# A change to a kernel

A Trainium2 kernel in Tile for eight cores. Each change is traced through the code before it is run; then its result is given, and at the end why.

## The inputs

From the reference program:

~~~python
D_MODEL = 1024
BATCH = 1
SEQ = 512
DEPTH = 1
CHUNK = 64
Q_BLOCK = 128
EPS = 1e-6
SB_HEADS = 8
SB_HEAD_DIM = 64
SB_WIDTH = SB_HEADS * SB_HEAD_DIM
MLA_HEADS = 8
MLA_NOPE_DIM = 64
MLA_ROPE_DIM = 32
MLA_V_DIM = 64
MLA_Q_LORA = 384
MLA_KV_LORA = 256
MLA_QK_DIM = MLA_NOPE_DIM + MLA_ROPE_DIM
MLA_WIDTH = MLA_HEADS * MLA_V_DIM
ROPE_THETA = 10000.0
N_BRANCH = 2
IN_SPLIT_SIZES = (SB_WIDTH, SB_WIDTH, SB_WIDTH, SB_WIDTH,
                  MLA_Q_LORA, MLA_KV_LORA, MLA_ROPE_DIM, MLA_WIDTH,
                  N_BRANCH * D_MODEL)
IN_COLS = sum(IN_SPLIT_SIZES)
DEPTH_2 = 2
N_MIXERS = 2
N_HEADS = 16
HEAD_DIM = D_MODEL // N_HEADS
CONV_WIDTH = 3
D_FF = 4 * D_MODEL
PLE_DIM = 256
N_ATTN = (DEPTH_2 + 1) // 2
N_CONV = DEPTH_2 // 2
RMS_EPS = 1e-6
NEG_INF = -1e30
_drawn_inputs = setup_float32
def setup_float32(seed=0):
    out = dict(first_inputs(seed))
    for name, value in second_inputs(seed + 1).items():
        if name != "x":
            out[name + "_2"] = value
    return out
def setup_float32(seed=0):
    import zlib
    import numpy as np
    out = dict(_drawn_inputs(seed))
    spreads = {}
    factors = {'norm_in_g': 8.0, 'b_gate': 5.283, 'q_norm_g': 8.0, 'kv_norm_g': 8.0, 'norm_f_g': 4.138}
    for name, (base, spread) in spreads.items():
        noise = np.random.default_rng([zlib.crc32(name.encode()), seed]).standard_normal(out[name].shape)
        drawn = base * np.exp(spread * noise) if base else spread * noise
        out[name] = __import__('jax').numpy.asarray(drawn.astype(out[name].dtype))
    for name, factor in factors.items():
        out[name] = (out[name] * factor).astype(out[name].dtype)
    return out
def setup_inputs():
    return {k: jnp.asarray(v).astype(jnp.bfloat16) for k, v in setup_float32(0).items()}
~~~

## The kernel

This version passes the check below. Parts that the changes do not touch are left out, as marked.

~~~python
import numpy as np
import ml_dtypes
import concourse.bass as bass
import concourse.tile as tile
from concourse import mybir
bf = mybir.dt.bfloat16
f16 = mybir.dt.float16
f32 = mybir.dt.float32
AF = mybir.ActivationFunctionType
ALU = mybir.AluOpType
AX = mybir.AxisListType
ALL = ("core_a", "core_b", "hbm")
EPS = 1e-6
BIG = -1e30
def input_shard_spec():
    return {
        "x": (None, ALL, None),
        "p_2": (None, None, ALL, None),
        "conv_w_2": (None, None, ALL),
        "w_q_up": (None, None, ALL),
        "w_kv_up": (None, None, ALL),
        "w_mlp_up_2": (None, None, ALL),
        "w_mlp_down_2": (None, ALL, None),
    }
def _const_table():
    i = np.arange(128)
    r, c = i[:, None], i[None, :]
    ident = (r == c).astype(np.float32)
    ntri = -(r > c).astype(np.float32)
    ntrii = -(r >= c).astype(np.float32)
    sbmask = np.where(r >= c, BIG, 0.0)
    triinc = (r <= c).astype(np.float32)
    mla1 = np.where((r < 64) & (c >= 64), BIG, 0.0)
    mla2 = mla1.T
    fox1 = np.where(c > r, BIG, 0.0)
    fox2 = np.where(r > c, BIG, 0.0)
    sela = np.where((r == 0) | (r == 2), 1.0, 0.0) + 0.0 * c
# ... lines 38 to 40 left out
def _rope_table():
    half = 16
    inv = (10000.0 ** (-np.arange(half, dtype=np.float32) / half)).astype(np.float32)
    ang = np.arange(512, dtype=np.float32)[None, :] * inv[:, None]
    cos, sin = np.cos(ang), np.sin(ang)
    return np.concatenate([cos, cos, -sin, sin], axis=0).astype(np.float32)
def kernel(tc, ins, outs):
    nc = tc.nc
    groups = [list(range(8))]
    NSEM = 40
    DEPTH = 4
    const_dram = nc.inline_tensor(_const_table(), "consttab")
    rope_dram = nc.inline_tensor(_rope_table(), "ropetab")
    with (
# ... lines 55 to 57 left out
        tc.sbuf_pool(name="work", bufs=1) as work,
        tc.psum_pool(name="psb", bufs=7) as psb,
        tc.psum_pool(name="psw", bufs=1) as psw,
    ):
        nc.scalar.preload_act_table_set("natural_log_exp_and_others")
        pid = nc.sync.partition_id()
        loads = []
        gate = [None]
        SYNC = mybir.DependencyInfo(mybir.DependencyClass.Sync, mybir.DependencyReason.DATA)
        def load(out, in_):
            d = nc.sync.dma_start(out=out, in_=in_)
            if len(loads) >= DEPTH:
                tc.add_manual_dep(d.ins, loads[-DEPTH].ins.name, SYNC, reason="load depth")
            if gate[0] is not None:
                tc.add_manual_dep(d.ins, gate[0].name, SYNC, reason="load window")
                gate[0] = None
            loads.append(d)
            return d
        def kload(t, view, n, step=1, cols=slice(None)):
            for k in range(0, n, step):
                load(t[:, k:k + step, cols], view[:, k:k + step, :])
        def kview(w):
            return w.rearrange("(k p) c -> p k c", p=128)
        hTT = one.tile([128, 8, 512], f16, name="hTT")
        hT = [hTT[:, 2 * c:2 * c + 2] for c in range(4)]
        loraT = one.tile([128, 6, 512], f16, name="loraT")
        oR = one.tile([128, 8, 64], bf, name="oR")
        gR = one.tile([128, 2, 8, 64], f16, name="gR")
        yR = one.tile([128, 8, 64], bf, name="yR")
        o2R = one.tile([128, 8, 64], bf, name="o2R")
# ... lines 88 to 91 left out
        x_tm = one.tile([64, 1024], bf, name="x_tm", tag="xtm")
        ct = one.tile([128, 1408], bf, name="ct")
        ident, ntri, ntrii, triinc, sbmask, mla1, mla2, fox1, fox2, sela, selb = [
            ct[:, 128 * i:128 * (i + 1)] for i in range(11)]
        gr0 = one.tile([8, 128], bf, name="gr0")
        gr = one.tile([109, 128], bf, name="gr")
        sr = one.tile([5, 128], bf, name="sr")
        rope = one.tile([128, 512], f32, name="rope", tag="rope")
        ropek = one.tile([128, 64], f32, name="ropek")
        w_in = kview(ins["w_in"][0])
        wlora = wbig.tile([128, 8, 1024], bf, name="wlora", tag="w")
        wg = wlora[:, :, 704:960]
        whead = one.tile([128, 8, 320], bf, name="whead")
        wq = one.tile([128, 3, 128], bf, name="wq")
        wqv = kview(ins["w_q_up"][0])
        wkv = one.tile([128, 2, 128], bf, name="wkv")
        wai = kview(ins["w_attn_in_2"][0])
        wat = one.tile([128, 8, 386], bf, name="wat")
        bfg = one.tile([128, 2], bf, name="bfg")
        p_tm = one.tile([64, 2, 256], bf, name="p_tm", tag="ptm")
        wci = one.tile([128, 8, 384], bf, name="wci")
        wci_v = kview(ins["w_conv_in_2"][0])
        wup, wdn, wpp, wpg = [None] * 2, [None] * 2, [None] * 2, [None] * 2
        def wslot(nm):
            return wbig.tile([128, 8, 1024], bf, name=nm, tag="w")
        nc.sync.dma_start(out=x_tm[:], in_=ins["x"][0])
        nc.sync.dma_start(out=ct[:, 0:128], in_=const_dram[:, 0:128])
        nc.sync.dma_start(out=gr0[:], in_=ins["norm_in_g"][0].rearrange("(k c) -> k c", c=128))
        nc.scalar.dma_start(out=gr[8:104], in_=ins["norm_g_2"].rearrange("l n (k c) -> (l n k) c", c=128))
        nc.scalar.dma_start(out=gr[104:107], in_=ins["q_norm_g"][0].rearrange("(k c) -> k c", c=128))
        nc.scalar.dma_start(out=gr[107:109], in_=ins["kv_norm_g"][0].rearrange("(k c) -> k c", c=128))
        nc.scalar.dma_start(out=gr[0:8], in_=ins["norm_f_g"].rearrange("(k c) -> k c", c=128))
        def lhead(i):
            base, j = ((0, 0), (512, 1), (1024, 4), (1536, 2), (2720, 3))[i]
            load(whead[:, :, 64 * j:64 * j + 64], w_in[:, :, bass.ds(pid * 64 + base, 64)])
        lhead(0)
        lhead(1)
        for c in range(4):
            load(wlora[:, 2 * c:2 * c + 2, 0:672], w_in[:, 2 * c:2 * c + 2, 2048:2720])
        load(ropek[64:128, :], rope_dram[:, bass.ds(pid * 64, 64)])
        def loads0():
            load(ct[:, 128:1408], const_dram[:, 128:1408])
            load(wq[:, :, 0:96], wqv)
            load(wq[:, :, 96:112], wqv[:, :, 80:96])
            load(wq[:, :, 112:128], wqv[:, :, 64:80])
            load(wkv[:], kview(ins["w_kv_up"][0]))
            lhead(3)
            lhead(4)
            load(rope[64:128, :], rope_dram[:, :])
            load(sr[0:2], ins["b_gate"][0].rearrange("(m c) -> m c", m=2)[:, bass.ds(pid * 128, 128)])
            load(sr[2:5], ins["conv_w_2"][0])
            lhead(2)
        def loads1():
            for i in range(2):
                load(wg[:, :, 128 * i:128 * i + 128], w_in[:, :, bass.ds(pid * 128 + 3232 + 1024 * i, 128)])
            wo, wout = wslot("wo"), wslot("wout")
            for c in range(4):
                for h, nm in ((0, "w_o_sb"), (64, "w_o_mla")):
                    load(wo[h:h + 64, 2 * c:2 * c + 2, :], ins[nm][0].rearrange("(r p) c -> p r c", p=64)[:, 2 * c:2 * c + 2, :])
            kload(wout, kview(ins["w_out"][0]), 8)
            load(p_tm[:], ins["p_2"][:, 0].rearrange("l t c -> t l c"))
            return wo, wout
        def loads2():
            for i in (2, 0, 1):
                load(wat[:, :, 128 * i:128 * i + 128], wai[:, :, bass.ds(pid * 128 + 1024 * i, 128)])
                if i == 2:
                    load(wat[:, :, 384:386], wai[:, :, bass.ds(pid * 2 + 3072, 2)])
                    load(bfg[:], ins["b_forget_2"][0:1, bass.ds(pid * 2, 2)].to_broadcast([128, 2]))
            wao = wslot("wao")
            kload(wao, kview(ins["w_attn_out_2"][0]), 8)
            return wao
        def mlp_loads(l):
            wup[l] = wmlp.tile([128, 8, 512], bf, name=f"wup{l}", tag="up")
            wdn[l] = wmlp.tile([128, 4, 1024], bf, name=f"wdn{l}", tag="dn")
            kload(wup[l], kview(ins["w_mlp_up_2"][l]), 8, 2)
            kload(wdn[l], kview(ins["w_mlp_down_2"][l]), 4)
        def ple_loads(l):
            wpp[l] = wmlp.tile([128, 2, 1024], bf, name=f"wpp{l}", tag="pp")
            kload(wpp[l], kview(ins["w_ple_proj_2"][l]), 2)
            wpg[l] = wslot(f"wpg{l}")
            kload(wpg[l], kview(ins["w_ple_gate_2"][l]), 8)
        def conv_loads():
            for i in (1, 2, 0):
                load(wci[:, :, 128 * i:128 * i + 128], wci_v[:, :, bass.ds(pid * 128 + 1024 * i, 128)])
            wco = wslot("wco")
            kload(wco, kview(ins["w_conv_out_2"][0]), 8)
            return wco
        ones = one.tile([128, 128], bf, name="ones")
        nones = one.tile([128, 128], bf, name="nones")
        epsc = one.tile([128, 1], f32, name="epsc")
        wrm = one.tile([128, 512], bf, name="wrm")
# ... lines 183 to 185 left out
        dummy = psw.tile([128, 512], f32, name="dummy")
        def warm(n):
            for _ in range(n):
                nc.tensor.matmul(dummy[:], wrm[:, 0:128], wrm[:], start=True, stop=True)
        def bank(nm, shape=(128, 512), dt=f32):
            return psb.tile(list(shape), dt, name=nm, tag="b")
        def small(nm, shape=(128, 64), dt=f32):
            return psb.tile(list(shape), dt, name=nm, tag="b")
        def act(out, in_, fn, **kw):
            return nc.scalar.activation(out, in_, fn, **kw)
        V = nc.vector
        G0 = one.tile([128, 8], f32, name="G0")
        G = one.tile([128, 109], f32, name="G")
        cw = one.tile([128, 5], f32, name="cw")
        def gvec(i):
            return G0[:] if i == 0 else G[:, 8 * i - 8:8 * i]
        def bcast_t(g, n=64):
            return g.unsqueeze(2).to_broadcast([128, g.shape[1], n])
        def bcast_k(v, k=8):
            return v.unsqueeze(1).to_broadcast([128, k, v.shape[1]])
        def wt(nm, dt=f32, shape=(128, 8, 64), tag=None, bufs=2):
            return work.tile(list(shape), dt, name=nm, tag=tag or f"t{dt}_{shape}", bufs=bufs)
        def var(sq, n=8, off=0, nm="var"):
            ps = small(nm)
            for k in range(n):
                nc.tensor.matmul(ps[:], ones[:], sq[:, off + k, :], start=k == 0, stop=k == n - 1)
            return ps
        def lnv(ps, n, nm="lnv"):
            l = wt(nm, shape=(128, 64), tag="row", bufs=6)
            act(l[:], ps[:], AF.Ln, scale=1.0 / n, bias=epsc[:])
            return l
        def expo(l, s, nm="inv"):
            o = wt(nm, shape=(128, 64), tag="row", bufs=6)
            inv_ins.append(act(o[:], l[:], AF.Exp, scale=s).ins)
            return o
        inv_ins = []
        def dense(w, h, nm):
            ps = [bank(f"{nm}{i}", (128, 4, 64)) for i in range(2)]
            for m in range(8):
                for k in range(8):
                    nc.tensor.matmul(ps[m // 4][:, m % 4, :], w[:, k, 128 * m:128 * m + 128], h[:, k, :],
                                     start=k == 0, stop=k == 7)
            return ps
        E = mybir.EngineType
# ... lines 230 to 232 left out
        ):
            semi = [0]
            mm = nc.tensor.matmul
            def allgather(dst, src, pat=None):
                if pat is None:
                    pat = "R p k t -> S p k R t"
                    dst = dst.rearrange("p k (r t) -> p k r t", r=8)
                s = cc.sems[semi[0]]
                semi[0] += 1
                inc = cc.remote_dma_broadcast_einops(dst, src, remote_sem=s, repeat=pat)
                cc.wait_inc(s, inc, acquire=[dst])
            def alltoall(dst, src, pat="R p S f -> S p R f"):
                s = cc.sems[semi[0]]
                semi[0] += 1
                inc = cc.remote_dma_broadcast_einops(dst, src, remote_sem=s, rearrange=pat)
                cc.wait_inc(s, inc, acquire=[dst])
            def mul_gather(dst, src, inv):
                for c in range(4):
                    sl = slice(2 * c, 2 * c + 2)
                    V.tensor_tensor(out=dst[:, sl, :], in0=src[:, sl, :], in1=bcast_k(inv[:], 2), op=ALU.mult)
                    allgather(hT[c], dst[:, sl, :])
            def hk(k):
                return hT[k // 2][:, k % 2, :]
            def hblk(k, j):
                return hT[k // 2][:, k % 2, 128 * j:128 * j + 128]
            H2 = (slice(0, 4), slice(4, 8))
            def resid_norm(x, m, g, g2, nm, w=(2, 6)):
# ... lines 260 to 277 left out
                for h in H2:
                    V.tensor_tensor(out=t2[:, h, :], in0=xo[:, h, :], in1=bcast_t(g2[:, h]), op=ALU.mult)
                inv2 = expo(lnv(var(sq2), 1024), -0.5)
                return xo, t2, inv2
            warm(6)
            xT = small("xT", (128, 8, 64), bf)
            for k in range(8):
                nc.tensor.transpose(xT[:, k, :], x_tm[:, 128 * k:128 * k + 128], ident[0:64, 0:64])
            gp0 = small("gp0", (128, 8), bf)
            nc.tensor.transpose(gp0[:], gr0[:, :], ident[0:8, 0:8])
            sq0 = wt("sq0", bf, tag="sq")
            act(sq0[:], xT[:], AF.Square)
            V.tensor_copy(out=G0[:], in_=gp0[:])
            xs = wt("xs0", tag="xs")
            V.tensor_copy(out=xs[:], in_=xT[:])
            xg = wt("xg0", tag="tn")
            V.tensor_tensor(out=xg[:], in0=xs[:], in1=bcast_t(gvec(0)), op=ALU.mult)
            warm(1)
            inv0 = expo(lnv(var(sq0), 1024), -0.5)
            warm(4)
            h_own = one.tile([128, 8, 64], f16, name="h_own")
            mul_gather(h_own, xg, inv0)
            gate[0] = inv_ins[-1]
            loads0()
            W1 = loads1()
            warm(2)
            PM = nc.gpsimd.memset
            qsb, ksb, qm, km, qA, qB, kf = [
                work.tile([128, 512], f16, name=n, tag="qk", bufs=7) for n in ("qsb", "ksb", "qm", "km", "qA", "qB", "kf")]
            vsb, vm, vA, vB = [work.tile([128, 4, 128], f16, name=n, tag="vv", bufs=4) for n in ("vsb", "vm", "vA", "vB")]
            lora_own = one.tile([128, 6, 64], f16, name="lora_own")
            nones_, crow = nones, one.tile([128, 512], bf, name="crow_s")
# ... lines 310 to 312 left out
            PM(nones[:], -1.0)
            act(wlora[:, :, 672:688], wlora[:, :, 656:672], AF.Copy)
            act(wlora[:, :, 688:704], wlora[:, :, 640:656], AF.Copy)
            gps = small("gps", (128, 109), bf)
            nc.tensor.transpose(gps[:], gr[:, :], ident[0:109, 0:109])
            V.tensor_copy(out=G[:], in_=gps[:])
            cps = bank("cps", (128, 6, 64))
            for m in range(5):
                for k in range(8):
                    mm(cps[:, m, :], wlora[:, k, 128 * m:128 * m + 128], h_own[:, k, :], start=k == 0, stop=k == 7)
            for k in range(8):
                mm(cps[64:128, 5, :], wlora[:, k, 640:704], h_own[:, k, :], start=k == 0, stop=k == 7)
            sqc = wt("sqc", bf, shape=(128, 5, 64), tag="sq")
            act(sqc[:], cps[:, 0:5, :], AF.Square)
            cg = wt("cg", shape=(128, 5, 64), tag="tn")
            V.tensor_tensor(out=cg[:], in0=cps[:, 0:5, :], in1=bcast_t(G[:, 104:109]), op=ALU.mult)
            vq, vk = var(sqc, 3, 0), var(sqc, 2, 3)
            lq, lk = lnv(vq, 384), lnv(vk, 256)
            ivq, ivk = expo(lq, -0.5), expo(lk, -0.5)
            kr = wt("kr", shape=(128, 64), tag="kr", bufs=1)
            V.tensor_tensor(out=kr[64:128], in0=cps[64:128, 5, :], in1=ropek[64:128], op=ALU.mult)
            V.tensor_tensor(out=lora_own[64:96, 5, :], in0=kr[64:96], in1=kr[96:128], op=ALU.add)
            V.tensor_tensor(out=lora_own[:, 0:3, :], in0=cg[:, 0:3, :], in1=bcast_k(ivq[:], 3), op=ALU.mult)
            V.tensor_tensor(out=lora_own[:, 3:5, :], in0=cg[:, 3:5, :], in1=bcast_k(ivk[:], 2), op=ALU.mult)
            allgather(loraT[:], lora_own[:])
            PM(qm[96:128], 0.0)
            PM(km[96:128], 0.0)
            PM(vsb[:, :, 64:128], 0.0)
            PM(vm[:, :, 0:64], 1.0)
            PM(qA[64:128], 0.0)
            PM(qB[0:64], 0.0)
# ... lines 344 to 346 left out
            wgf = one.tile([128, 8, 128], bf, name="wgf", tag="xtm")
            g2f = one.tile([128, 8], f32, name="g2f")
            dcw = one.tile([128, 3, 128], bf, name="dcw")
# ... lines 350 to 358 left out
            SO = {1: 0, 3: 384, 2: 512, 0: 768}
            SW = {i: 512 - 128 * i for i in range(4)}
            mn = one.tile([128, 1280], f16, name="mn", tag="A0")
            rl = one.tile([128, 1280], f16, name="rl", tag="A1")
            nz = one.tile([128, 1280], f16, name="nz", tag="A2")
            wT = one.tile([128, 1280], f16, name="wT", tag="A3")
            SG = (((1, 3), 0, 512), ((2,), 512, 256), ((0,), 768, 512))
            zs = {}
            for blocks, base, width in SG:
                z = zs[base] = bank(f"z{blocks[0]}", (128, width))
                for i in blocks:
                    o = SO[i] - base
                    mm(z[:, o:o + SW[i]], ksb[:, 128 * i:128 * i + 128], qsb[:, 128 * i:512], start=True, stop=False)
                    mm(z[:, o:o + 128], ident, sbmask, start=False, stop=True)
            def split(base, width):
                z, sl = zs[base], slice(base, base + width)
                V.tensor_scalar(out=mn[:, sl], in0=z[:], scalar1=-60000.0, scalar2=0.0, op0=ALU.max, op1=ALU.min)
                V.tensor_scalar(out=rl[:, sl], in0=z[:], scalar1=60000.0, scalar2=0.0, op0=ALU.min, op1=ALU.max)
                V.tensor_tensor(out=nz[:, sl], in0=mn[:, sl], in1=rl[:, sl], op=ALU.subtract)
            def spexp(base, width):
                act(nz[:, base:base + width], nz[:, base:base + width], AF.Exp)
                act(nz[:, base:base + width], nz[:, base:base + width], AF.Ln, bias=1.0)
            SC = 96.0 ** -0.5
            qps = bank("qps")
# ... lines 383 to 388 left out
            for k in range(8):
                mm(gtps[:], whead[:, k, 128:256], hk(k), start=k == 0, stop=k == 7)
            split(0, 512)
            split(512, 256)
            act(qm[0:64], qps[0:64], AF.Copy, scale=SC)
            act(km[0:64], kps[0:64], AF.Copy)
            spexp(0, 512)
            spexp(512, 256)
            V.tensor_copy(out=km[64:96], in_=loraT[64:96, 5, :])
            rt = wt("rt", shape=(128, 512), tag="sba", bufs=2)
            V.scalar_tensor_tensor(out=rt[64:128], in0=qps[64:128], scalar=SC, in1=rope[64:128], op0=ALU.mult, op1=ALU.mult)
            V.tensor_tensor(out=qm[64:96], in0=rt[64:96], in1=rt[96:128], op=ALU.add)
            split(768, 512)
            spexp(768, 512)
            class Softmax:
                def __init__(self, q, k, v, mask1, mask2, nm, extra=None, bias=None):
                    self.__dict__.update(q=q, k=k, v=v, mask1=mask1, mask2=mask2, nm=nm, extra=extra, bias=bias)
                    self.mx = one.tile([128, 4], f32, name="mx" + nm)
                    self.dg = work.tile([128, 4, 128], bf, name="dg" + nm, tag="dg", bufs=2)
                    self.z, self.P = [None] * 4, [None] * 4
                def p1(self, i):
                    W = 128 * (i + 1)
                    z = self.z[i] = bank(f"zq{self.nm}{i}", (128, W))
                    mm(z[:], self.q[:, 128 * i:W], self.k[:, 0:W], start=True, stop=False)
                    mm(z[:, W - 128:W], ident, self.mask1, start=False, stop=self.extra is None)
                def p1x(self, i):
                    if self.extra is not None:
                        mm(self.z[i][:], self.extra[0], self.extra[1][:, 0:128 * (i + 1)], start=False, stop=True)
                def mxdg(self, i):
                    V.reduce_max(self.mx[:, i:i + 1], self.z[i][:], axis=AX.X)
                    V.tensor_scalar(out=self.dg[:, i, :], in0=ident, scalar1=self.mx[:, i:i + 1], scalar2=-1.0,
                                    op0=ALU.mult, op1=ALU.mult)
                def p2(self, j):
                    W = 512 - 128 * j
                    z = bank(f"zk{self.nm}{j}", (128, W))
                    mm(z[:], self.k[:, 128 * j:128 * j + 128], self.q[:, 128 * j:512], start=True, stop=False)
                    mm(z[:, 0:128], ident, self.mask2, start=False, stop=False)
                    mm(z[:].rearrange("p (i t) -> p i t", t=128), ones[:], self.dg[:, j:4, :], start=False, stop=True)
                    self.P[j] = wt(f"P{self.nm}{j}", f16, shape=(128, W), tag="P", bufs=4)
                    if self.bias is None:
                        act(self.P[j][:], z[:], AF.Exp)
                    else:
                        act(self.P[j][:], z[:], AF.Exp, bias=self.bias[j])
                def pv(self):
                    self.o = bank("op" + self.nm)
                    for j in range(4):
                        mm(self.o[:, 128 * j:512], self.v[:, j, :], self.P[j][:], start=j == 0, stop=j == 3)
            M = Softmax(qm, km, vm, mla1, mla2, "m")
            lw = {}
            def lw_static(blocks, base, width):
                lw[base] = bank(f"lw{blocks[0]}", (128, width))
                sl = slice(base, base + width)
                mm(lw[base][:], ident, mn[:, sl], start=True, stop=False)
                mm(lw[base][:], ntri, rl[:, sl], start=False, stop=False)
                for i in blocks:
                    o, W = SO[i] - base, SW[i]
                    for j in range(3, i, -1):
                        mm(lw[base][:, o + 128 * (j - i):o + W], nones[:], rl[:, SO[j]:SO[j] + SW[j]], start=False, stop=False)
            def lw_dyn(blocks, base, width):
                for i in blocks:
                    o, W = SO[i] - base, SW[i]
                    for j in range(3, i, -1):
                        mm(lw[base][:, o + 128 * (j - i):o + W], nones[:], nz[:, SO[j]:SO[j] + SW[j]], start=False, stop=False)
                mm(lw[base][:], ntrii, nz[:, base:base + width], start=False, stop=True)
                act(wT[:, base:base + width], lw[base][:], AF.Exp)
            sil = one.tile([128, 512], f32, name="sil")
            sa = wt("sasil", shape=(128, 512), tag="sba", bufs=2)
            V.tensor_scalar_max(sil[:], gtps[:], -80.0)
            for i in range(4):
                M.p1(i)
                M.mxdg(i)
            vv = bank("vv", (128, 8, 64))
            vps, vmps = vv[:, 0:4, :], vv[:, 4:8, :]
            for j in range(4):
                for k in range(8):
                    mm(vps[:, j, :], hblk(k, j), whead[:, k, 256:320], start=k == 0, stop=k == 7)
            for j in range(4):
                for k in range(2):
                    mm(vmps[:, j, :], loraT[:, 3 + k, 128 * j:128 * j + 128], wkv[:, k, 64:128], start=k == 0, stop=k == 1)
            lw_static(*SG[0])
            act(vsb[:, :, 0:64], vps, AF.Copy)
            act(vm[:, :, 64:128], vmps, AF.Copy)
            lw_static(*SG[1])
            lw_dyn(*SG[1])
            lw_dyn(*SG[0])
            act(sa[:], sil[:], AF.Exp, scale=-1.0)
            act(sa[:], sa[:], AF.Ln, bias=1.0)
            act(sa[:], sa[:], AF.Exp, scale=-1.0)
            V.tensor_tensor(out=sil[:], in0=sil[:], in1=sa[:], op=ALU.mult)
            lw_static(*SG[2])
            gl = one.tile([128, 2, 8, 64], f16, name="gl")
            bcw = small("bcw", (128, 5), bf)
            nc.tensor.transpose(bcw[:], sr[:, :], ident[0:5, 0:5])
            V.tensor_copy(out=cw[:], in_=bcw[:])
            ga = one.tile([128, 2, 8, 64], f16, name="ga")
            def branch_gate(i):
                ps = bank(f"gl{i}")
                for k in range(8):
                    mm(ps[:], wg[:, k, 128 * i:128 * i + 128], hk(k), start=k == 0, stop=k == 7)
                act(gl[:, i].rearrange("p s t -> p (s t)"), ps[:], AF.Identity, bias=cw[:, i:i + 1])
                alltoall(gR[:, i], gl[:, i])
            for j in range(4):
                M.p2(j)
            lw_dyn(*SG[2])
            osb = bank("osb")
            for i in range(4):
                mm(osb[:, 128 * i:512], vsb[:, i, :], wT[:, SO[i]:SO[i] + SW[i]], start=i == 0, stop=i == 3)
            o_cat = one.tile([128, 8, 64], bf, name="o_cat")
            V.tensor_tensor(out=o_cat[0:64].rearrange("p s t -> p (s t)"), in0=osb[0:64], in1=sil[0:64], op=ALU.mult)
            M.pv()
            rd = work.tile([128, 512], f32, name="rd", tag="rd", bufs=2)
            act(rd[64:128], M.o[0:64], AF.Ln)
            act(rd[64:128], rd[64:128], AF.Exp, scale=-1.0)
            V.tensor_tensor(out=sil[64:128], in0=M.o[64:128], in1=sil[64:128], op=ALU.mult)
            V.tensor_tensor(out=o_cat[64:128].rearrange("p s t -> p (s t)"), in0=sil[64:128], in1=rd[64:128], op=ALU.mult)
            alltoall(oR[:], o_cat[:])
            branch_gate(0)
            branch_gate(1)
            for k in range(8):
                nc.gpsimd.tensor_scalar_mul(wgf[:, k, :], ones[:], g2f[:, k:k + 1])
            wo, wout = W1
            ys = bank("ys", (128, 8, 64))
            ym = bank("ym", (128, 8, 64))
            for m in range(8):
                for r in range(8):
                    mm(ys[:, m, :], wo[0:64, r, 128 * m:128 * m + 128], oR[0:64, r, :], start=r == 0, stop=r == 7)
                    i_ = mm(ym[:, m, :], wo[64:128, r, 128 * m:128 * m + 128], oR[64:128, r, :], start=r == 0, stop=r == 7)
                    if m == 0 and r == 0:
                        gate[0] = i_.ins
                        W2 = loads2()
            mg = []
            for i, yp in enumerate((ys, ym)):
                V.tensor_scalar_max(gR[:, i], gR[:, i], -80.0)
                gx = wt(f"gx{i}", tag="sba", shape=(128, 512))
                gv = gx[:].rearrange("p (r t) -> p r t", r=8)
                act(gv, gR[:, i], AF.Exp, scale=-1.0)
                act(gx[:], gx[:], AF.Ln, bias=1.0)
                act(ga[:, i], gv, AF.Exp, scale=-1.0)
                mg.append(wt(f"m{i}", f16, tag="hn"))
                V.tensor_tensor(out=mg[i][:], in0=yp[:], in1=ga[:, i], op=ALU.mult)
            warm(4)
            mer = wt("mer", bf, tag="sq")
            V.tensor_add(mer[:], mg[0][:], mg[1][:])
            yo = dense(wout, mer, "yo")
            x1, xf, xfa = wt("x1", tag="xs"), wt("xf", tag="tn"), wt("xfa", tag="tu")
            sq1 = wt("sq1", bf, tag="sq")
            for h in H2:
# ... lines 536 to 550 left out
            V.tensor_tensor(out=xfa[:], in0=xf[:], in1=bcast_t(gvec(2)), op=ALU.mult)
            warm(4)
            mul_gather(wt("ha0", f16, tag="hn"), xfa, inva)
            warm(8)
            xs = wt("xsb", tag="xs")
            V.tensor_tensor(out=xs[:], in0=xf[:], in1=bcast_k(invf[:]), op=ALU.mult)
            wao = W2
            vps = [bank(f"fv{jj}", (128, 2, 130)) for jj in range(2)]
            qps, kps = bank("fq"), bank("fk")
            def fqk(c):
                for k in (2 * c, 2 * c + 1):
                    if k == 2:
                        gate[0] = mm(kps[:], wat[:, k, 128:256], hk(k), start=k == 0, stop=k == 7).ins
                        mm(qps[:], wat[:, k, 0:128], hk(k), start=k == 0, stop=k == 7)
                        continue
                    mm(qps[:], wat[:, k, 0:128], hk(k), start=k == 0, stop=k == 7)
                    mm(kps[:], wat[:, k, 128:256], hk(k), start=k == 0, stop=k == 7)
            fqk(0)
            fqk(1)
            for j in range(4):
                for k in range(8):
                    mm(vps[j // 2][:, j % 2, :], hblk(k, j), wat[:, k, 256:386], start=k == 0, stop=k == 7)
            fqk(2)
            fqk(3)
            mlp_loads(0)
            ple_loads(0)
            fl = one.tile([128, 4, 2], f32, name="fl")
            for jj in range(2):
                V.tensor_tensor(out=fl[:, 2 * jj:2 * jj + 2, :], in0=vps[jj][:, :, 128:130],
                                in1=bfg[:].unsqueeze(1).to_broadcast([128, 2, 2]), op=ALU.add)
            fa = one.tile([128, 4, 2], f32, name="fa")
            lf = one.tile([128, 4, 2], f32, name="lf")
# ... lines 583 to 586 left out
            lfh = one.tile([128, 2, 4, 2], bf, name="lfh")
# ... lines 588 to 600 left out
            negc = one.tile([128, 4, 2], f32, name="negc")
            V.tensor_scalar_mul(negc[:], cps2[:], -1.0)
            chl = one.tile([128, 4, 4], bf, name="chl")
# ... lines 604 to 607 left out
            FA = Softmax(qA, kf, vA, fox1, fox2, "f0", (sela, crow), [negc[:, j, 0:1] for j in range(4)])
            FB = Softmax(qB, kf, vB, fox1, fox2, "f1", (selb, crow), [negc[:, j, 1:2] for j in range(4)])
# ... lines 610 to 627 left out
            o2 = one.tile([128, 8, 64], bf, name="o2")
            rf = [work.tile([128, 512], f32, name=f"rf{i}", tag="rd", bufs=2) for i in range(2)]
# ... lines 630 to 636 left out
            V.tensor_tensor(out=o2[lo].rearrange("p s t -> p (s t)"), in0=FA.o[lo], in1=rf[0][lo], op=ALU.mult)
            FB.pv()
            act(rf[1][hi], FB.o[lo], AF.Ln)
            act(rf[1][hi], rf[1][hi], AF.Exp, scale=-1.0)
            V.tensor_tensor(out=o2[hi].rearrange("p s t -> p (s t)"), in0=FB.o[hi], in1=rf[1][hi], op=ALU.mult)
            alltoall(o2R[:], o2[:])
            for j in range(3):
                nc.gpsimd.tensor_scalar_mul(dcw[:, j, :], ident, cw[:, 2 + j:3 + j])
            pT = [one.tile([128, 2, 64], bf, name=f"pT{l}") for l in range(2)]
            for l in range(2):
# ... lines 647 to 653 left out
            def mlp_ple(xs, t2, inv2, l, after_up, after_ple, gnext):
# ... lines 655 to 658 left out
                u = [one.tile([128, 1280], bf, name=f"u{m}_{l}", tag=f"A{m}")[:, 0:512] for m in range(4)]
# ... lines 660 to 691 left out
                def reduce(c):
                    o = 2 * c % 4
                    for r in range(8):
                        mm(fsum[c // 2][:, o:o + 2, :], ident, fR[c][:, r, :, :], start=r == 0, stop=r == 7)
# ... lines 696 to 722 left out
            def up0(i):
                gate[0] = i
                W3.append(conv_loads())
            def ple0():
                gate[0] = inv_ins[-1]
                mlp_loads(1)
# ... lines 729 to 733 left out
            zx = one.tile([128, 514], bf, name="zx", tag="rope")
# ... lines 735 to 758 left out
            ob = one.tile([128, 512], bf, name="ob", tag="ptm")
# ... lines 760 to 773 left out
~~~

## The check

Each version is built for the chip and then run in the instruction-level simulator with its race detector on. The run must end, and the outputs must be finite and agree with the reference within bounds. A version can fail by a data race, a semaphore race, a deadlock, NaN or inf, wrong values, a read of memory that it has not written, or a refusal by the build. The simulator fills memory that was never written with NaN and refuses most reads of bytes that still belong to an earlier tile. Tile gives a tile its slot at its first write; tiles of one tag take their slots in the order in which the code first writes them, while other ready work may be reordered; a deadlock over slots is found when the kernel is built.

## Change 1, to the kernel above

~~~diff
--- before.py
+++ after.py
@@ -28,7 +28,7 @@
     ident = (r == c).astype(np.float32)
     ntri = -(r > c).astype(np.float32)
     ntrii = -(r >= c).astype(np.float32)
-    sbmask = np.where(r >= c, BIG, 0.0)
+    sbmask = np.where(r >= c, -30000.0, 0.0)
     triinc = (r <= c).astype(np.float32)
     mla1 = np.where((r < 64) & (c >= 64), BIG, 0.0)
     mla2 = mla1.T
@@ -60,12 +60,13 @@
         tc.psum_pool(name="psw", bufs=1) as psw,
     ):
         nc.scalar.preload_act_table_set("natural_log_exp_and_others")
-        pid = nc.sync.partition_id()
         loads = []
         gate = [None]
         SYNC = mybir.DependencyInfo(mybir.DependencyClass.Sync, mybir.DependencyReason.DATA)
-        def load(out, in_):
+        def load(out, in_, tiny=False):
             d = nc.sync.dma_start(out=out, in_=in_)
+            if tiny:
+                return d
             if len(loads) >= DEPTH:
                 tc.add_manual_dep(d.ins, loads[-DEPTH].ins.name, SYNC, reason="load depth")
             if gate[0] is not None:
@@ -94,7 +95,8 @@
         ident, ntri, ntrii, triinc, sbmask, mla1, mla2, fox1, fox2, sela, selb = [
             ct[:, 128 * i:128 * (i + 1)] for i in range(11)]
         gr0 = one.tile([8, 128], bf, name="gr0")
-        gr = one.tile([109, 128], bf, name="gr")
+        gr = one.tile([104, 128], bf, name="gr")
+        grc = one.tile([5, 128], bf, name="grc")
         sr = one.tile([5, 128], bf, name="sr")
         rope = one.tile([128, 512], f32, name="rope", tag="rope")
         ropek = one.tile([128, 64], f32, name="ropek")
@@ -115,31 +117,28 @@
         def wslot(nm):
             return wbig.tile([128, 8, 1024], bf, name=nm, tag="w")
         nc.sync.dma_start(out=x_tm[:], in_=ins["x"][0])
-        nc.sync.dma_start(out=ct[:, 0:128], in_=const_dram[:, 0:128])
-        nc.sync.dma_start(out=gr0[:], in_=ins["norm_in_g"][0].rearrange("(k c) -> k c", c=128))
-        nc.scalar.dma_start(out=gr[8:104], in_=ins["norm_g_2"].rearrange("l n (k c) -> (l n k) c", c=128))
-        nc.scalar.dma_start(out=gr[104:107], in_=ins["q_norm_g"][0].rearrange("(k c) -> k c", c=128))
-        nc.scalar.dma_start(out=gr[107:109], in_=ins["kv_norm_g"][0].rearrange("(k c) -> k c", c=128))
-        nc.scalar.dma_start(out=gr[0:8], in_=ins["norm_f_g"].rearrange("(k c) -> k c", c=128))
+        nc.scalar.dma_start(out=ct[:, 0:128], in_=const_dram[:, 0:128])
+        nc.scalar.dma_start(out=gr0[:], in_=ins["norm_in_g"][0].rearrange("(k c) -> k c", c=128))
+        nc.scalar.dma_start(out=grc[0:3], in_=ins["q_norm_g"][0].rearrange("(k c) -> k c", c=128))
+        nc.scalar.dma_start(out=grc[3:5], in_=ins["kv_norm_g"][0].rearrange("(k c) -> k c", c=128))
+        def gain_loads():
+            nc.scalar.dma_start(out=gr[8:104], in_=ins["norm_g_2"].rearrange("l n (k c) -> (l n k) c", c=128))
+            nc.scalar.dma_start(out=gr[0:8], in_=ins["norm_f_g"].rearrange("(k c) -> k c", c=128))
         def lhead(i):
             base, j = ((0, 0), (512, 1), (1024, 4), (1536, 2), (2720, 3))[i]
             load(whead[:, :, 64 * j:64 * j + 64], w_in[:, :, bass.ds(pid * 64 + base, 64)])
-        lhead(0)
-        lhead(1)
         for c in range(4):
             load(wlora[:, 2 * c:2 * c + 2, 0:672], w_in[:, 2 * c:2 * c + 2, 2048:2720])
+        pid = nc.sync.partition_id()
         load(ropek[64:128, :], rope_dram[:, bass.ds(pid * 64, 64)])
         def loads0():
-            load(ct[:, 128:1408], const_dram[:, 128:1408])
             load(wq[:, :, 0:96], wqv)
-            load(wq[:, :, 96:112], wqv[:, :, 80:96])
-            load(wq[:, :, 112:128], wqv[:, :, 64:80])
             load(wkv[:], kview(ins["w_kv_up"][0]))
+            load(rope[64:128, :], rope_dram[:, :])
             lhead(3)
             lhead(4)
-            load(rope[64:128, :], rope_dram[:, :])
-            load(sr[0:2], ins["b_gate"][0].rearrange("(m c) -> m c", m=2)[:, bass.ds(pid * 128, 128)])
-            load(sr[2:5], ins["conv_w_2"][0])
+            load(sr[0:2], ins["b_gate"][0].rearrange("(m c) -> m c", m=2)[:, bass.ds(pid * 128, 128)], tiny=True)
+            load(sr[2:5], ins["conv_w_2"][0], tiny=True)
             lhead(2)
         def loads1():
             for i in range(2):
@@ -148,15 +147,19 @@
             for c in range(4):
                 for h, nm in ((0, "w_o_sb"), (64, "w_o_mla")):
                     load(wo[h:h + 64, 2 * c:2 * c + 2, :], ins[nm][0].rearrange("(r p) c -> p r c", p=64)[:, 2 * c:2 * c + 2, :])
-            kload(wout, kview(ins["w_out"][0]), 8)
+            kload(wout, kview(ins["w_out"][0])[:, 0:5], 5)
+            return wo, wout
+        def loads1b(wout):
+            for k in range(5, 8):
+                load(wout[:, k:k + 1], kview(ins["w_out"][0])[:, k:k + 1])
             load(p_tm[:], ins["p_2"][:, 0].rearrange("l t c -> t l c"))
-            return wo, wout
         def loads2():
             for i in (2, 0, 1):
                 load(wat[:, :, 128 * i:128 * i + 128], wai[:, :, bass.ds(pid * 128 + 1024 * i, 128)])
                 if i == 2:
                     load(wat[:, :, 384:386], wai[:, :, bass.ds(pid * 2 + 3072, 2)])
-                    load(bfg[:], ins["b_forget_2"][0:1, bass.ds(pid * 2, 2)].to_broadcast([128, 2]))
+                    load(bfg[:], ins["b_forget_2"][0:1, bass.ds(pid * 2, 2)].to_broadcast([128, 2]), tiny=True)
+        def wao_loads():
             wao = wslot("wao")
             kload(wao, kview(ins["w_attn_out_2"][0]), 8)
             return wao
@@ -195,7 +198,8 @@
             return nc.scalar.activation(out, in_, fn, **kw)
         V = nc.vector
         G0 = one.tile([128, 8], f32, name="G0")
-        G = one.tile([128, 109], f32, name="G")
+        Gc = one.tile([128, 5], f32, name="Gc")
+        G = one.tile([128, 104], f32, name="G")
         cw = one.tile([128, 5], f32, name="cw")
         def gvec(i):
             return G0[:] if i == 0 else G[:, 8 * i - 8:8 * i]
@@ -279,7 +283,7 @@
                     V.tensor_tensor(out=t2[:, h, :], in0=xo[:, h, :], in1=bcast_t(g2[:, h]), op=ALU.mult)
                 inv2 = expo(lnv(var(sq2), 1024), -0.5)
                 return xo, t2, inv2
-            warm(6)
+            warm(5)
             xT = small("xT", (128, 8, 64), bf)
             for k in range(8):
                 nc.tensor.transpose(xT[:, k, :], x_tm[:, 128 * k:128 * k + 128], ident[0:64, 0:64])
@@ -288,18 +292,20 @@
             sq0 = wt("sq0", bf, tag="sq")
             act(sq0[:], xT[:], AF.Square)
             V.tensor_copy(out=G0[:], in_=gp0[:])
-            xs = wt("xs0", tag="xs")
-            V.tensor_copy(out=xs[:], in_=xT[:])
             xg = wt("xg0", tag="tn")
-            V.tensor_tensor(out=xg[:], in0=xs[:], in1=bcast_t(gvec(0)), op=ALU.mult)
+            V.tensor_tensor(out=xg[:], in0=xT[:], in1=bcast_t(gvec(0)), op=ALU.mult)
             warm(1)
             inv0 = expo(lnv(var(sq0), 1024), -0.5)
             warm(4)
             h_own = one.tile([128, 8, 64], f16, name="h_own")
             mul_gather(h_own, xg, inv0)
             gate[0] = inv_ins[-1]
-            loads0()
-            W1 = loads1()
+            lhead(0)
+            lhead(1)
+            load(ct[:, 128:1408], const_dram[:, 128:1408])
+            gain_loads()
+            xs = wt("xs0", tag="xs")
+            V.tensor_copy(out=xs[:], in_=xT[:])
             warm(2)
             PM = nc.gpsimd.memset
             qsb, ksb, qm, km, qA, qB, kf = [
@@ -313,19 +319,19 @@
             PM(nones[:], -1.0)
             act(wlora[:, :, 672:688], wlora[:, :, 656:672], AF.Copy)
             act(wlora[:, :, 688:704], wlora[:, :, 640:656], AF.Copy)
-            gps = small("gps", (128, 109), bf)
-            nc.tensor.transpose(gps[:], gr[:, :], ident[0:109, 0:109])
-            V.tensor_copy(out=G[:], in_=gps[:])
             cps = bank("cps", (128, 6, 64))
             for m in range(5):
                 for k in range(8):
                     mm(cps[:, m, :], wlora[:, k, 128 * m:128 * m + 128], h_own[:, k, :], start=k == 0, stop=k == 7)
             for k in range(8):
                 mm(cps[64:128, 5, :], wlora[:, k, 640:704], h_own[:, k, :], start=k == 0, stop=k == 7)
+            gpc = small("gpc", (128, 5), bf)
+            nc.tensor.transpose(gpc[:], grc[:, :], ident[0:5, 0:5])
+            V.tensor_copy(out=Gc[:], in_=gpc[:])
             sqc = wt("sqc", bf, shape=(128, 5, 64), tag="sq")
             act(sqc[:], cps[:, 0:5, :], AF.Square)
             cg = wt("cg", shape=(128, 5, 64), tag="tn")
-            V.tensor_tensor(out=cg[:], in0=cps[:, 0:5, :], in1=bcast_t(G[:, 104:109]), op=ALU.mult)
+            V.tensor_tensor(out=cg[:], in0=cps[:, 0:5, :], in1=bcast_t(Gc[:]), op=ALU.mult)
             vq, vk = var(sqc, 3, 0), var(sqc, 2, 3)
             lq, lk = lnv(vq, 384), lnv(vk, 256)
             ivq, ivk = expo(lq, -0.5), expo(lk, -0.5)
@@ -333,8 +339,16 @@
             V.tensor_tensor(out=kr[64:128], in0=cps[64:128, 5, :], in1=ropek[64:128], op=ALU.mult)
             V.tensor_tensor(out=lora_own[64:96, 5, :], in0=kr[64:96], in1=kr[96:128], op=ALU.add)
             V.tensor_tensor(out=lora_own[:, 0:3, :], in0=cg[:, 0:3, :], in1=bcast_k(ivq[:], 3), op=ALU.mult)
-            V.tensor_tensor(out=lora_own[:, 3:5, :], in0=cg[:, 3:5, :], in1=bcast_k(ivk[:], 2), op=ALU.mult)
+            gate[0] = V.tensor_tensor(out=lora_own[:, 3:5, :], in0=cg[:, 3:5, :], in1=bcast_k(ivk[:], 2), op=ALU.mult).ins
+            warm(4)
             allgather(loraT[:], lora_own[:])
+            gps = small("gps", (128, 104), bf)
+            nc.tensor.transpose(gps[:], gr[:, :], ident[0:104, 0:104])
+            V.tensor_copy(out=G[:], in_=gps[:])
+            loads0()
+            nc.gpsimd.tensor_copy(out=wq[:, :, 96:112], in_=wq[:, :, 80:96])
+            nc.gpsimd.tensor_copy(out=wq[:, :, 112:128], in_=wq[:, :, 64:80])
+            W1 = loads1()
             PM(qm[96:128], 0.0)
             PM(km[96:128], 0.0)
             PM(vsb[:, :, 64:128], 0.0)
@@ -371,9 +385,10 @@
                     mm(z[:, o:o + SW[i]], ksb[:, 128 * i:128 * i + 128], qsb[:, 128 * i:512], start=True, stop=False)
                     mm(z[:, o:o + 128], ident, sbmask, start=False, stop=True)
             def split(base, width):
-                z, sl = zs[base], slice(base, base + width)
-                V.tensor_scalar(out=mn[:, sl], in0=z[:], scalar1=-60000.0, scalar2=0.0, op0=ALU.max, op1=ALU.min)
-                V.tensor_scalar(out=rl[:, sl], in0=z[:], scalar1=60000.0, scalar2=0.0, op0=ALU.min, op1=ALU.max)
+                sl = slice(base, base + width)
+                act(nz[:, sl], zs[base][:], AF.Copy)
+                V.tensor_scalar(out=mn[:, sl], in0=nz[:, sl], scalar1=-60000.0, scalar2=0.0, op0=ALU.max, op1=ALU.min)
+                V.tensor_scalar(out=rl[:, sl], in0=nz[:, sl], scalar1=60000.0, scalar2=0.0, op0=ALU.min, op1=ALU.max)
                 V.tensor_tensor(out=nz[:, sl], in0=mn[:, sl], in1=rl[:, sl], op=ALU.subtract)
             def spexp(base, width):
                 act(nz[:, base:base + width], nz[:, base:base + width], AF.Exp)
@@ -391,15 +406,20 @@
             split(0, 512)
             split(512, 256)
             act(qm[0:64], qps[0:64], AF.Copy, scale=SC)
-            act(km[0:64], kps[0:64], AF.Copy)
             spexp(0, 512)
             spexp(512, 256)
+            V.tensor_copy(out=km[0:64], in_=kps[0:64])
             V.tensor_copy(out=km[64:96], in_=loraT[64:96, 5, :])
             rt = wt("rt", shape=(128, 512), tag="sba", bufs=2)
             V.scalar_tensor_tensor(out=rt[64:128], in0=qps[64:128], scalar=SC, in1=rope[64:128], op0=ALU.mult, op1=ALU.mult)
             V.tensor_tensor(out=qm[64:96], in0=rt[64:96], in1=rt[96:128], op=ALU.add)
+            sil = one.tile([128, 512], f32, name="sil")
+            sa = wt("sasil", shape=(128, 512), tag="sba", bufs=2)
             split(768, 512)
+            V.tensor_scalar_max(sil[:], gtps[:], -80.0)
             spexp(768, 512)
+            act(sa[:], sil[:], AF.Exp, scale=-1.0)
+            act(sa[:], sa[:], AF.Ln, bias=1.0)
             class Softmax:
                 def __init__(self, q, k, v, mask1, mask2, nm, extra=None, bias=None):
                     self.__dict__.update(q=q, k=k, v=v, mask1=mask1, mask2=mask2, nm=nm, extra=extra, bias=bias)
@@ -451,9 +471,6 @@
                         mm(lw[base][:, o + 128 * (j - i):o + W], nones[:], nz[:, SO[j]:SO[j] + SW[j]], start=False, stop=False)
                 mm(lw[base][:], ntrii, nz[:, base:base + width], start=False, stop=True)
                 act(wT[:, base:base + width], lw[base][:], AF.Exp)
-            sil = one.tile([128, 512], f32, name="sil")
-            sa = wt("sasil", shape=(128, 512), tag="sba", bufs=2)
-            V.tensor_scalar_max(sil[:], gtps[:], -80.0)
             for i in range(4):
                 M.p1(i)
                 M.mxdg(i)
@@ -466,30 +483,33 @@
                 for k in range(2):
                     mm(vmps[:, j, :], loraT[:, 3 + k, 128 * j:128 * j + 128], wkv[:, k, 64:128], start=k == 0, stop=k == 1)
             lw_static(*SG[0])
-            act(vsb[:, :, 0:64], vps, AF.Copy)
-            act(vm[:, :, 64:128], vmps, AF.Copy)
+            V.tensor_copy(out=vsb[:, :, 0:64], in_=vps)
+            V.tensor_copy(out=vm[:, :, 64:128], in_=vmps)
             lw_static(*SG[1])
             lw_dyn(*SG[1])
             lw_dyn(*SG[0])
-            act(sa[:], sil[:], AF.Exp, scale=-1.0)
-            act(sa[:], sa[:], AF.Ln, bias=1.0)
+            lw_static(*SG[2])
+            lw_dyn(*SG[2])
             act(sa[:], sa[:], AF.Exp, scale=-1.0)
             V.tensor_tensor(out=sil[:], in0=sil[:], in1=sa[:], op=ALU.mult)
-            lw_static(*SG[2])
             gl = one.tile([128, 2, 8, 64], f16, name="gl")
             bcw = small("bcw", (128, 5), bf)
             nc.tensor.transpose(bcw[:], sr[:, :], ident[0:5, 0:5])
             V.tensor_copy(out=cw[:], in_=bcw[:])
-            ga = one.tile([128, 2, 8, 64], f16, name="ga")
             def branch_gate(i):
-                ps = bank(f"gl{i}")
-                for k in range(8):
-                    mm(ps[:], wg[:, k, 128 * i:128 * i + 128], hk(k), start=k == 0, stop=k == 7)
-                act(gl[:, i].rearrange("p s t -> p (s t)"), ps[:], AF.Identity, bias=cw[:, i:i + 1])
+                gx = wt(f"gx{i}", tag="sba", shape=(128, 512))
+                gf = gl[:, i].rearrange("p s t -> p (s t)")
+                for c in ((slice(0, 512),), (slice(0, 256), slice(256, 512)))[i]:
+                    ps = bank(f"gl{i}", (128, c.stop - c.start))
+                    for k in range(8):
+                        mm(ps[:], wg[:, k, 128 * i:128 * i + 128], hk(k)[:, c], start=k == 0, stop=k == 7)
+                    V.tensor_scalar(out=gx[:, c], in0=ps[:], scalar1=cw[:, i:i + 1], scalar2=-80.0, op0=ALU.add, op1=ALU.max)
+                    act(gx[:, c], gx[:, c], AF.Exp, scale=-1.0)
+                    act(gx[:, c], gx[:, c], AF.Ln, bias=1.0)
+                    gate[0] = act(gf[:, c], gx[:, c], AF.Exp, scale=-1.0).ins
                 alltoall(gR[:, i], gl[:, i])
             for j in range(4):
                 M.p2(j)
-            lw_dyn(*SG[2])
             osb = bank("osb")
             for i in range(4):
                 mm(osb[:, 128 * i:512], vsb[:, i, :], wT[:, SO[i]:SO[i] + SW[i]], start=i == 0, stop=i == 3)
@@ -500,10 +520,12 @@
             act(rd[64:128], M.o[0:64], AF.Ln)
             act(rd[64:128], rd[64:128], AF.Exp, scale=-1.0)
             V.tensor_tensor(out=sil[64:128], in0=M.o[64:128], in1=sil[64:128], op=ALU.mult)
-            V.tensor_tensor(out=o_cat[64:128].rearrange("p s t -> p (s t)"), in0=sil[64:128], in1=rd[64:128], op=ALU.mult)
+            gate[0] = V.tensor_tensor(out=o_cat[64:128].rearrange("p s t -> p (s t)"), in0=sil[64:128], in1=rd[64:128], op=ALU.mult).ins
+            loads1b(W1[1])
             alltoall(oR[:], o_cat[:])
             branch_gate(0)
             branch_gate(1)
+            loads2()
             for k in range(8):
                 nc.gpsimd.tensor_scalar_mul(wgf[:, k, :], ones[:], g2f[:, k:k + 1])
             wo, wout = W1
@@ -512,21 +534,12 @@
             for m in range(8):
                 for r in range(8):
                     mm(ys[:, m, :], wo[0:64, r, 128 * m:128 * m + 128], oR[0:64, r, :], start=r == 0, stop=r == 7)
-                    i_ = mm(ym[:, m, :], wo[64:128, r, 128 * m:128 * m + 128], oR[64:128, r, :], start=r == 0, stop=r == 7)
-                    if m == 0 and r == 0:
-                        gate[0] = i_.ins
-                        W2 = loads2()
+                    mm(ym[:, m, :], wo[64:128, r, 128 * m:128 * m + 128], oR[64:128, r, :], start=r == 0, stop=r == 7)
             mg = []
             for i, yp in enumerate((ys, ym)):
-                V.tensor_scalar_max(gR[:, i], gR[:, i], -80.0)
-                gx = wt(f"gx{i}", tag="sba", shape=(128, 512))
-                gv = gx[:].rearrange("p (r t) -> p r t", r=8)
-                act(gv, gR[:, i], AF.Exp, scale=-1.0)
-                act(gx[:], gx[:], AF.Ln, bias=1.0)
-                act(ga[:, i], gv, AF.Exp, scale=-1.0)
                 mg.append(wt(f"m{i}", f16, tag="hn"))
-                V.tensor_tensor(out=mg[i][:], in0=yp[:], in1=ga[:, i], op=ALU.mult)
-            warm(4)
+                V.tensor_tensor(out=mg[i][:], in0=yp[:], in1=gR[:, i], op=ALU.mult)
+            warm(6)
             mer = wt("mer", bf, tag="sq")
             V.tensor_add(mer[:], mg[0][:], mg[1][:])
             yo = dense(wout, mer, "yo")
@@ -553,8 +566,8 @@
             mul_gather(wt("ha0", f16, tag="hn"), xfa, inva)
             warm(8)
             xs = wt("xsb", tag="xs")
-            V.tensor_tensor(out=xs[:], in0=xf[:], in1=bcast_k(invf[:]), op=ALU.mult)
-            wao = W2
+            gate[0] = V.tensor_tensor(out=xs[:], in0=xf[:], in1=bcast_k(invf[:]), op=ALU.mult).ins
+            wao = wao_loads()
             vps = [bank(f"fv{jj}", (128, 2, 130)) for jj in range(2)]
             qps, kps = bank("fq"), bank("fk")
             def fqk(c):
@@ -573,7 +586,6 @@
             fqk(2)
             fqk(3)
             mlp_loads(0)
-            ple_loads(0)
             fl = one.tile([128, 4, 2], f32, name="fl")
             for jj in range(2):
                 V.tensor_tensor(out=fl[:, 2 * jj:2 * jj + 2, :], in0=vps[jj][:, :, 128:130],
@@ -638,7 +650,8 @@
             FB.pv()
             act(rf[1][hi], FB.o[lo], AF.Ln)
             act(rf[1][hi], rf[1][hi], AF.Exp, scale=-1.0)
-            V.tensor_tensor(out=o2[hi].rearrange("p s t -> p (s t)"), in0=FB.o[hi], in1=rf[1][hi], op=ALU.mult)
+            gate[0] = V.tensor_tensor(out=o2[hi].rearrange("p s t -> p (s t)"), in0=FB.o[hi], in1=rf[1][hi], op=ALU.mult).ins
+            ple_loads(0)
             alltoall(o2R[:], o2[:])
             for j in range(3):
                 nc.gpsimd.tensor_scalar_mul(dcw[:, j, :], ident, cw[:, 2 + j:3 + j])
~~~

### Trace

1. Hunks in order.
 - `sbmask` becomes -30000.
 - `pid` is read later. `load` gets `tiny`, which skips depth and gate.
 - `gr` shrinks to 104 rows and `grc` (5 rows) is new. Small loads move to `nc.scalar`; `gain_loads`, `loads1b` and `wao_loads` are split off.
 - `G` splits into `Gc` [128,5] and `G` [128,104].
 - `xg` reads `xT` in PSUM, and `xs` is copied later.
 - `gps` moves behind the lora gather. `wq` columns 96:128 are copied on GpSimd.
 - `split` goes through `nz`. `km`, `vsb` and `vm` copies move to VectorE.
 - `sil`/`sa` and `lw_dyn(*SG[2])` move earlier.
 - `branch_gate` computes the sigmoid before the exchange, the second call in halves; `ga` goes.
 - `loads2`, `wao_loads` and `ple_loads(0)` move later, with new gates.

2. Is `pid` bound before use? `lhead` closes over it and is now first called after `mul_gather`. The assignment sits before the `ropek` load, the first printed use. `loads0`, `loads2` and `conv_loads` all run later. Bound.

3. Gains. `grc[0:3]` and `grc[3:5]` fill all five rows before `nc.tensor.transpose(gpc[:], grc[:, :], ident[0:5, 0:5])`. `ident` is written by the scalar-queue DMA into `ct[:, 0:128]`. `gr[8:104]` and `gr[0:8]` fill all 104 rows. `gvec(i)` reads `G[:, 8*i-8:8*i]`, so i = 13 ends at 104. Old columns 104:109 had the one printed reader, `cg`, which now reads `Gc[:]` with q at 0:3 and kv at 3:5, in the same order. The five-element bf16 transpose zeroes one half-word after its end, as the Trainium skill's PSUM page states; `gpc` has that bank to itself, so nothing is lost.

4. `V.tensor_tensor(out=xg[:], in0=xT[:], in1=bcast_t(gvec(0)), ...)` has one PSUM input and one SBUF input. The PSUM page allows one PSUM tensor input and reads at any dtype. `xs` then copies the same `xT`, which holds its bank until that copy. Banks first written from there: xT, gp0, var, cps, gpc, vq, vk make seven; the eighth, `gps`, needs the slot of one that has been released. The `xs` copy stands earlier in the code, and so do the last readers of gp0 and var, so a slot comes free.

5. Gates: can a gated load be needed by its own gate? `lhead(0)` waits on inv0, which needs `x_tm`, `gr0` and `ident`, all issued earlier. `loads0` waits on the last lora multiply. That needs wlora (four loads), `ropek`, `grc`, `h_own` and `ones`, none from `loads0`. Its first call, `load(wq[:, :, 0:96], wqv)`, takes the gate. `loads1b` waits on `o_cat`, which needs q/k/v weights, `wkv`, `rope` and whead, all issued before it. `wout[:, 5:8]` is first needed in `dense`, after `o_cat`.

6. `loads2` is called after `branch_gate(1)`, so its gate is the last Exp there, which needs `wg` (from `loads1`) and `sr` (from `loads0`). `wao_loads` waits on `xs`, and `ple_loads(0)` on `o2`. The fqk gate set at k == 2 falls to `mlp_loads(0)`; k == 2 reads `wat`, filled by `loads2`. `tiny` loads return before the gate test and never steal a gate; in `loads2` the non-tiny `wat` load comes first. No cycle appears on the sync queue.

7. Slots of tag "w": first writes remain wlora, wo, wout, wao, wpg0, wco, wpg1. The pool's `bufs` is in a line left out, but each later tile is loaded after the code of an equal or larger set of readers than before, so moving loads later adds no wait on a later reader. `ple_loads(0)` still stands before the definition and use of `mlp_ple`. Does anything omitted use wpg0 earlier? Printed lines show none.

8. `wq`: columns 0:96 arrive by DMA, then GpSimd copies 80:96 to 96:112 and 64:80 to 112:128, the same source columns as the removed loads. SBUF on both sides is legal for GpSimd. Each core works on its own partitions, and Tile orders the copy behind the DMA. The following memsets wait behind it; the DMA is gated only on lora, which needs none of those memsets.

9. `split`: `act(nz[:, sl], zs[base][:], AF.Copy)` writes f16. With BIG it would have made -inf; with -30000, masked elements are the score minus about 29952 in bf16, inside f16's 65504. Could a score lift a masked element above zero? That needs about 30000. With unit rows times a gain near 8, q and k entries are expected around 8, if w_in is scaled ordinarily, and 64 products give hundreds to a few thousand. The projection scale is omitted, so this stays an estimate. Masked: rl = 0, mn ≈ -30000, nz = mn, Exp = 0, Ln(1) = 0; `lw` ≈ -30000, wT = 0, as before. Unmasked values were rounded to f16 already in `mn` and `rl`.

10. In-place `nz`: two VectorE reads, then `mn - rl` over `nz`, then Exp and Ln. The accesses are through one tile, so Tile orders them. `lw_dyn(*SG[2])` reads nz at 0, 384, 512 and 768; all three spexp calls come earlier. Its accumulation runs start in `lw_static`, stop in `ntrii`.

11. PSUM tag "b" through this stretch: `gtps` is released by the earlier `V.tensor_scalar_max`. vv, lw1, lw2 are live together at most with the p1 banks' tail; every release precedes the allocation seven places on. lw0 is released by its Exp before p2's four banks. osb and M.o are read before gl0, gl1, gl1. No shortage.

12. Tag "sba" (two slots): rt, sa, gx0, gx1. gx0 needs rt done, by `qm[64:96]`; gx1 needs sa done, by the `sil` multiply. Both stand earlier.

13. `branch_gate(1)`: c = 0:256, then 256:512; `ps` is [128,256] and `hk(k)[:, c]` matches. `gx` = max(ps + bias, -80); Exp reaches about 5.5e34, finite in f32; Exp(-80) goes to zero in f16. Both halves fill `gf` before `alltoall(gR[:, 1], gl[:, 1])`. The receiver multiplies `yp` by `gR[:, i]`, one PSUM operand, so the sigmoid is applied once. Only permutation lies between, so sending the result is equivalent.

14. Can a peer overwrite `hT` while `branch_gate` reads it? A peer's ha0 gather needs mer, hence this core's `gl[:, 1]`, which follows its last `hk` matmul. Closed. The count and order of exchanges do not change, so `cc.sems` indices agree.

15. Nothing found fails. The riskiest access is the f16 write of raw scores into `nz`, closed by the -30000 mask and by the clamps at ±60000; the residual doubt is score size and the omitted lines. The forecast is a pass.

Verdict before the run: it passes the check (chance of passing: 84 in 100).

### Result

The version passed the check.

## Why change 1 passed

A near version produced NaN or inf:

~~~text
concourse.bass_interp.WorkerFailure: Worker process crashed during simulation: 1 (exit code 1), 2 (exit code 1), 4 (exit code 1), 5 (exit code 1), 6 (exit code 1), 7 (exit code 1)
Worker 1 raised bass_rust.NonfiniteError: nz_397 has 16512 nonfinite elements, 25.1953125%
(The other workers' errors are in this exception's `raised`, and on stderr.)
~~~

From that version to this one (the hunks that bear on the fault; 12 others are left out):

~~~diff
--- before.py
+++ after.py
@@ -29,5 +29,5 @@
     ntri = -(r > c).astype(np.float32)
     ntrii = -(r >= c).astype(np.float32)
-    sbmask = np.where(r >= c, BIG, 0.0)
+    sbmask = np.where(r >= c, -30000.0, 0.0)
     triinc = (r <= c).astype(np.float32)
     mla1 = np.where((r < 64) & (c >= 64), BIG, 0.0)
~~~

The weakest place is the first instruction of the new `split`, `act(nz[:, sl], zs[base][:], AF.Copy)`. It writes masked scores from a PSUM bank into an f16 tile, before the clamp at -60000 reads them. `sbmask = np.where(r >= c, -30000.0, 0.0)` keeps that write finite. The constant becomes -29952 in bf16, so a masked value leaves f16's ±65504 only if its score is below -35552 or above 95456.

No hunk given as bearing on the fault touches `split`, so the near version is taken to have the same one, but with `BIG` in the mask, so f16 turned about -1e30 into -inf. The message's count fits exactly: `split(0, 512)` writes 128 x 512 = 65536 elements and covers blocks 1 and 3. Each diagonal block masks 128 x 129 / 2 = 8256 elements, two make 16512, and that is 25.1953125%. The message does not name the instruction; the count makes that Copy the likely one.

The starting kernel could use `BIG` because `V.tensor_scalar` clamped `z[:]` itself, on its way into f16 `mn`. The rule, that a value written to an f16 tile which a later instruction reads must fit f16 when written, comes from the message read against the code. The other masks keep `BIG`, yet in the printed code their sums stay in f32 PSUM until `reduce_max` or Exp reads them. Score size on other inputs: not run.

On a chip. No chip run of this version is shown, and a pass in the simulator leaves that open.

The trace in hindsight. The forecast was right. Step 9 decided it: it named the f16 write, the -inf that `BIG` would give, and the mask that prevents it.

Step 15 is false in "closed by the -30000 mask and by the clamps at ±60000": the clamps read `nz` after the Copy has written f16, so they cannot stop an overflow there. The mask and the score size alone do.

Step 1 is false where it says that `loads2` moves later: its call stood inside the `ys`/`ym` loop and now stands before that loop, behind an earlier gate. Step 5 lists two entries that are not direct data inputs: `inv0` does not read `gr0`, and the last lora multiply does not take data from `ropek`. These entries hide no cycle, so its conclusion stands.

Step 9's score range was an estimate. The pass settles it for the inputs of the check only. Step 7 left the `bufs` of `wbig` and the users of wpg0 open; the clean build and run settle both in the simulator. The bank, slot and gate arguments of steps 4 to 6 and 11 to 13 recompute correctly on the printed lines.

To carry over. When a change copies masked scores into an f16 tile before the clamp, check that mask plus score fits f16 at that write; a later clamp does not protect it.
